# A change to a kernel

A Trainium2 kernel in raw Bass. Each change is traced through the code before it is run; then its result is given, and at the end why.

## The inputs

From the reference program:

~~~python
D_MODEL = 1024
BATCH = 1
SEQ = 1024
DEPTH = 1
SSM_GROUP = 16
SSM_STATE = 64
SSM_WIDTH = D_MODEL // 2
SSM_GROUPS = SSM_WIDTH // SSM_GROUP
HEAD_DIM = 64
ATTN_PATTERNS = ((128, 1), (512, 4), (2048, 16))
N_PATTERNS = len(ATTN_PATTERNS)
HEADS_PER_PATTERN = (D_MODEL // 2) // HEAD_DIM
N_ATTN_HEADS = N_PATTERNS * HEADS_PER_PATTERN
ATTN_WIDTH = N_ATTN_HEADS * HEAD_DIM
ATTN_OUT = HEADS_PER_PATTERN * HEAD_DIM
BLOCK = 128
N_IN = SSM_WIDTH + 3 * ATTN_WIDTH + 2 * D_MODEL
D_FF = 2816
CONV_WIDTH = 3
EPS = 1e-6
kernel_name = "hybrid_s5_dilated_attn_convffn"
_drawn_inputs = setup_inputs
def setup_inputs(seed: int = 0) -> dict:
    key = jax.random.key(seed)
    ks = jax.random.split(key, 24)
    f32 = jnp.float32
    def nrm(k, shape, scale):
        return jax.random.normal(k, shape, f32) * scale
    gp = (DEPTH, SSM_GROUPS, SSM_STATE)
    return {
        'x': nrm(ks[0], (BATCH, SEQ, D_MODEL), 1.0),
        'norm_mix_g': 1.0 + nrm(ks[1], (DEPTH, D_MODEL), 0.02),
        'w_in': nrm(ks[2], (DEPTH, D_MODEL, N_IN), D_MODEL ** -0.5),
        'ssm_lambda_re': -0.5 * jnp.exp(nrm(ks[3], gp, 0.05)),
        'ssm_lambda_im': jnp.broadcast_to(jnp.pi * jnp.arange(SSM_STATE, dtype=f32), gp) + nrm(ks[4], gp, 0.01),
        'ssm_log_dt': jax.random.uniform(ks[5], (DEPTH, SSM_GROUPS), f32, math.log(1e-3), math.log(1e-1)),
        'ssm_b_re': nrm(ks[6], (DEPTH, SSM_GROUPS, SSM_STATE, SSM_GROUP), (2 * SSM_GROUP) ** -0.5),
        'ssm_b_im': nrm(ks[7], (DEPTH, SSM_GROUPS, SSM_STATE, SSM_GROUP), (2 * SSM_GROUP) ** -0.5),
        'ssm_c_re': nrm(ks[8], (DEPTH, SSM_GROUPS, SSM_GROUP, SSM_STATE), SSM_STATE ** -0.5),
        'ssm_c_im': nrm(ks[9], (DEPTH, SSM_GROUPS, SSM_GROUP, SSM_STATE), SSM_STATE ** -0.5),
        'ssm_d': nrm(ks[10], (DEPTH, SSM_WIDTH), 1.0),
        'glu_w_val': nrm(ks[11], (DEPTH, SSM_WIDTH, D_MODEL), SSM_WIDTH ** -0.5),
        'glu_w_gate': nrm(ks[12], (DEPTH, SSM_WIDTH, D_MODEL), SSM_WIDTH ** -0.5),
        'q_norm_g': 1.0 + nrm(ks[13], (DEPTH, HEAD_DIM), 0.02),
        'k_norm_g': 1.0 + nrm(ks[14], (DEPTH, HEAD_DIM), 0.02),
        'w_attn_up': nrm(ks[15], (DEPTH, ATTN_OUT, D_MODEL), ATTN_OUT ** -0.5),
        'w_out': nrm(ks[16], (DEPTH, D_MODEL, D_MODEL), D_MODEL ** -0.5),
        'norm_ffn_g': 1.0 + nrm(ks[17], (DEPTH, D_MODEL), 0.02),
        'ffn_w_gate': nrm(ks[18], (DEPTH, D_MODEL, D_FF), D_MODEL ** -0.5),
        'ffn_w_up': nrm(ks[19], (DEPTH, D_MODEL, D_FF), D_MODEL ** -0.5),
        'ffn_conv_w': nrm(ks[20], (DEPTH, CONV_WIDTH, D_FF), CONV_WIDTH ** -0.5),
        'ffn_conv_b': nrm(ks[21], (DEPTH, D_FF), 0.01),
        'ffn_w_down': nrm(ks[22], (DEPTH, D_FF, D_MODEL), D_FF ** -0.5),
    }
def setup_inputs(seed=0):
    import zlib
    import numpy as np
    out = dict(_drawn_inputs(seed))
    spreads = {}
    factors = {'norm_mix_g': 6.747,
     'ssm_lambda_re': 8.0,
     'ssm_lambda_im': 2.804,
     'ssm_log_dt': 2.904,
     'ssm_b_re': 3.929,
     'ssm_b_im': 3.977,
     'ssm_c_re': 3.93,
     'ssm_c_im': 4.009,
     'q_norm_g': 8.0,
     'k_norm_g': 8.0,
     'norm_ffn_g': 3.701,
     'ffn_conv_b': 8.0}
    for name, (base, spread) in spreads.items():
        noise = np.random.default_rng([zlib.crc32(name.encode()), seed]).standard_normal(out[name].shape)
        drawn = base * np.exp(spread * noise) if base else spread * noise
        out[name] = __import__('jax').numpy.asarray(drawn.astype(out[name].dtype))
    for name, factor in factors.items():
        out[name] = (out[name] * factor).astype(out[name].dtype)
    return out
~~~

## The kernel

This version passes the check below. Parts that the changes do not touch are left out, as marked.

~~~python
from contextlib import ExitStack
import numpy as np
import concourse.bass as bass
from concourse import mybir
F32 = mybir.dt.float32
F32R = mybir.dt.float32r
ALU = mybir.AluOpType
ACT = mybir.ActivationFunctionType
P = 128
T = 1024
D = 1024
KC = D // P
HT = 512
DH = 64
HEADS = 8
HP = HEADS // 2
DIL = (1, 4, 16)
NPAT = len(DIL)
# ... lines 19 to 49 left out
        self.eng, self.sem, self.base, self.n = eng, sem, 0, 0
    def link(self, ins):
        self.n += 1
        ins.then_inc(self.sem, 1)
        self.eng.wait_ge(self.sem, self.base + self.n)
# ... lines 55 to 60 left out
def bass_hybrid_block(nc, xT, wblocks, wup, masks, consts, gmix, gffn, gqk, lam, bmat, cmat, dsk, cw, smallc, out):
    ctx = ExitStack()
    with ctx:
        def sem(name):
            return ctx.enter_context(nc.semaphore(name))
# ... lines 66 to 69 left out
        o_scr = nc.dram_tensor("o_scr", [HP, P, T], F32).ap()
# ... lines 71 to 118 left out
        with ExitStack() as s:
# ... lines 120 to 127 left out
            run_n = sb("run_n", [P, T])
            run_z = sb("run_z", [P, T])
            num = sb("num", [P, T])
            ab_h0 = sb("ab_h0", [P, 2, HT])
            t_num = sb("t_num", [P, 2, HT])
            t_z = sb("t_z", [P, HT])
# ... lines 134 to 136 left out
        with ExitStack() as s:
            sb = tensors(s)
            sb("over_a", [P, 9 * T + T + 2 * T + 4 * T + 4 * HT + HT])
            mask = [sb(f"mask{g}", [P, 2, 256]) for g in range(NPAT)]
# ... lines 141 to 157 left out
            ab = (ab_h0, ab_h1)
# ... lines 159 to 225 left out
            sb("over_t2", [P, 2 * T])
            dhi0 = sb("dhi0", [P, T], F32R)
            dlo0 = sb("dlo0", [P, T], F32R)
            x1r = sb("x1r", [P, KC, T])
            osb = sb("osb", [P, KC // 2, T])
            fhi = sb("fhi", [P, 2, T], F32R)
            flo = sb("flo", [P, 2, T], F32R)
            ff = sb("ff", [P, NF, T])
        dhi, dlo = (dhi0, whi[1]), (dlo0, wlo[1])
        stat = [hx[:], rtmp[:].rearrange("p a g k -> p (a g k)")]
        bank = [ctx.enter_context(nc.psum_tensor(f"bank{i}", [P, HT], F32)) for i in range(8)]
        b_proj, b_nb, b_s, b_t, b_o = bank[0:2], bank[2], bank[3:5], bank[5], bank[6:8]
        loaded = [sem(f"loaded{i}") for i in range(2)]
        hi_done, lo_done = sem("hi_done"), sem("lo_done")
        groups = sem("groups")
        gm_in, gq_in, gqk_done, xadd_done, gpre = (sem(x) for x in ("gm_in", "gq_in", "gqk_done", "xadd_done", "gpre"))
        const_in, cst_in, small_in, lam_in, x_in = sem("const_in"), sem("cst_in"), sem("small_in"), sem("lam_in"), [sem(f"x_in{i}") for i in range(KC)]
        dve_c, act_c, pool_c, waits = sem("dve_c"), sem("act_c"), sem("pool_c"), sem("waits")
        xsq_done, rs_done, ssx_done = sem("xsq_done"), sem("rs_done"), sem("ssx_done")
        prep_a, prep_b = sem("prep_a"), sem("prep_b")
        rot_done, rt_out = sem("rot_done"), sem("rt_out")
        rq_done, rden_done = sem("rq_done"), sem("rden_done")
        pev, sq_done, ss_done, rn_done, nrm_done = (sem(x) for x in ("pev", "sq_done", "ss_done", "rn_done", "nrm_done"))
        vt_done, vev_done = sem("vt_done"), sem("vev_done")
        s_done, smx_done, exp_done, t_done, tev, pv_done = (sem(x) for x in ("s_done", "smx_done", "exp_done", "t_done", "tev", "pv_done"))
# ... lines 251 to 257 stand in the diff
        zb_out = [sem(f"zb_out{i}") for i in range(2)]
        bc_in, tb_done, gt_done, gp_done = sem("bc_in"), sem("tb_done"), sem("gt_done"), sem("gp_done")
        tr_done, w1_done, kt_done, m_in = (sem(x) for x in ("tr_done", "w1_done", "kt_done", "m_in"))
        u_in, rt_in, v_done, state_done, y_done, y_ev, y_out = (
            sem(x) for x in ("u_in", "rt_in", "v_done", "state_done", "y_done", "y_ev", "y_out"))
        mm_zero = sem("mm_zero")
        y_in, ydu, yg_done, ysplit_hi, ysplit = [sem(f"y_in{i}") for i in range(HP)], sem("ydu"), sem("yg_done"), sem("ysplit_hi"), sem("ysplit")
        sga_done, sgt_done, zb_in, z_done = (sem(x) for x in ("sga_done", "sgt_done", "zb_in", "z_done"))
        zs_hi, zs_lo = sem("zs_hi"), sem("zs_lo")
        t2_done, kt_ev, ln_done = sem("t2_done"), sem("kt_ev"), sem("ln_done")
        xr_in = [sem(f"xr_in{i}") for i in range(2)]
        x1_done, x1_out = sem("x1_done"), sem("x1_out")
        hx_done, hhi_done, h_lo = sem("hx_done"), sem("hhi_done"), sem("h_lo")
        cv_done, gelu_done, ff_done = (sem(x) for x in ("cv_done", "gelu_done", "ff_done"))
        gs_done, tap_done = sem("gs_done"), sem("tap_done")
        tsc_done, tadd_done, thi_done, tlo_done = (sem(x) for x in ("tsc_done", "tadd_done", "thi_done", "tlo_done"))
        t_in = [sem(f"t_in{i}") for i in range(2)]
        pair_in = [sem(f"pair_in{i}") for i in range(2)]
        hi_p, lo_p, prod = sem("hi_p"), sem("lo_p"), sem("prod")
        copied, cdone, s_added = sem("copied"), sem("cdone"), sem("s_added")
        ff_out, ff_in = [sem(f"ff_out{i}") for i in range(2)], [sem(f"ff_in{i}") for i in range(2)]
        acc_done = sem("acc_done")
        fs_lo, down_used, tile_done = sem("fs_lo"), sem("down_used"), sem("tile_done")
        x1r_in, out_ready, out_done = sem("x1r_in"), sem("out_ready"), sem("out_done")
        def fbank(p, w, h):
            return bank[4 * (1 - p) + 2 * w + h][:]
# ... lines 284 to 302 left out
        def natural(ap, g, h):
            dil = DIL[g]
            v = ap.rearrange("p (i r) -> p r i", r=dil)
            return half(ap, h).rearrange("p (r i) -> p r i", r=1) if dil == 1 else v[:, h * dil // 2:(h + 1) * dil // 2, :]
        def split2(ap, g):
            dil = DIL[g]
            return ap.rearrange("p (r i) -> p r i", r=1 if dil == 1 else dil // 2)
# ... lines 310 to 325 left out
        def _(sp_):
# ... lines 327 to 337 left out
            for g in range(NPAT):
# ... lines 339 to 373 left out
            sp_.wait_ge(pool_dma, 16 * HP)
            for q in range(HP - 1):
                if q == 2:
                    sp_.wait_ge(osplit, 1)
                sp_.dma_start(o_st[:, q % 2, :], o_scr[q]).then_inc(o_in[q], 16)
            load(B_E1 + 3, wup[1], 1, HT)
            sp_.wait_ge(o_ready, 2 * HP)
# ... lines 381 to 505 left out
        def _(pool):
            chain = Chain(pool, pool_c)
            def lo(n, par, cols=1024):
                pool.wait_ge(hi_done, n + 1)
                pool.tensor_tensor(wlo[par][:, 0:cols], raw[par][:, 0:cols], whi[par][:, 0:cols].bitcast(F32),
                                   ALU.subtract).then_inc(lo_done, 1)
            link, tt = chain.link, pool.tensor_tensor
            def cmul(dr, di, ar, ai, br, bi, tmp):
                link(tt(dr, ar, br, ALU.mult))
                link(tt(tmp, ai, bi, ALU.mult))
                link(tt(dr, dr, tmp, ALU.subtract))
                link(tt(di, ai, br, ALU.mult))
                link(tt(tmp, ar, bi, ALU.mult))
                link(tt(di, di, tmp, ALU.add))
            def ssm_powers():
                pool.wait_ge(prep_a, 2)
                link(tt(pr[:, 8], pr[:, 7], pr[:, 7], ALU.mult))
                link(pool.tensor_scalar(er[:, 1], pr[:, 8], -2.0, 1.0, ALU.mult, ALU.add))
# ... lines 524 to 535 left out
            def ssm_ratio():
                lr, li = lam_s[:, 0], lam_s[:, 1]
                pool.wait_ge(rden_done, 1)
                link(pool.tensor_scalar(pr[:, 9], er[:, 1], -1.0, None, ALU.add))
                link(tt(pr[:, 10], pr[:, 9], lr, ALU.mult))
                link(tt(pr[:, 11], ei[:, 1], li, ALU.mult))
                link(tt(pr[:, 10], pr[:, 10], pr[:, 11], ALU.add))
# ... lines 543 to 545 left out
                link(tt(pr[:, 11], pr[:, 11], pr[:, 9], ALU.subtract))
# ... lines 547 to 557 left out
            def seeds(hp):
                pool.wait_ge(prep_b, 2)
                pool.wait_ge(rt_out, 32 * hp + 1)
                chain.link(pool.tensor_copy(rt0[:, :, :, 1], seed[:, bass.ds(RSTEP * hp, RB)]))
# ... lines 562 to 573 left out
            def tb_table(it):
# ... lines 575 to 578 left out
                chain.link(pool.tensor_tensor(tb[:], cr, b0, ALU.mult))
                chain.link(pool.tensor_tensor(ttmp[:, :, 0:CH], ci, b1, ALU.mult))
                chain.link(pool.tensor_tensor(tb[:], tb[:], ttmp[:, :, 0:CH], ALU.add))
                pool.sem_inc(tb_done, 1)
            def c_table(it, dst, x, y, lo_, n, done):
# ... lines 584 to 586 left out
                chain.link(pool.tensor_tensor(dst[:], cr, c0, ALU.mult))
                chain.link(pool.tensor_tensor(ttmp[:, :, 0:n], ci, c1, ALU.mult))
                chain.link(pool.tensor_tensor(dst[:], dst[:], ttmp[:, :, 0:n], ALU.add))
                pool.sem_inc(done, 1)
            def g_table(it):
                c_table(it, gg, g_a, g_b, 0, CH + 1, gt_done)
            def gp_table(it):
                c_table(it, gp, g_c, g_d, 1, CH, gp_done)
            def qk_scale(n, g, b, gi):
                pool.wait_ge(rn_done, 4 * n + gi + 1)
                pool.wait_ge(pev, 2 * (b + gi // 2) + gi % 2 + 1)
                dst = by_residue((qn if gi < 2 else kn)[g][:, :], g, gi % 2)
                src = rn[:, gi % 2, :].rearrange("p (i r) -> p i r", r=DIL[g])
                pool.tensor_tensor(dst, dst, src, ALU.mult).then_inc(nrm_done, 1)
            def first():
                pool.memset(rt0[:, :, 0, 0], 1.0)
                pool.memset(rt0[:, :, 1, 0], 0.0)
                pool.sem_inc(rt_out, 1)
                pool.dma_start(cws[:], cw).then_inc(pool_dma, 16)
                pool.memset(er[:, 0], 1.0)
                pool.memset(ei[:, 0], 0.0)
                lo(0, 0)
                lo(1, 1)
                ssm_powers()
                ssm_ratio()
                lo(2, 0)
                ssm_tables()
# ... lines 614 to 619 stand in the diff
                    if n is not None and j % 4 == 0:
                        k = j // 4 + 1
# ... lines 622 to 638 stand in the diff
                    if n is None and j == 0:
                        lo(B_E1, 0)
                        pool.wait_ge(prep_b, 2)
                        tb_table(0)
                    if n is None and j == 4:
# ... lines 644 to 652 stand in the diff
            stage_a(pool, first, slot, ublock)
            def e1(it, last=False):
                b = B_E1 + 4 * it
                lo(b + 1, 1, HT)
                lo(b + 2, 0)
                if not last:
                    pool.wait_ge(kt_done, it + 1)
                    tb_table(it + 1)
                lo(b + 3, 1, HT)
                lo(b + 4, 0)
                if not last:
                    pool.wait_ge(y_done, 2 * it + 2)
                    g_table(it + 1)
                    gp_table(it + 1)
            lo(B_E1 + 2, 0, HT)
            lo(B_E1 + 3, 1, HT)
            pool.wait_ge(kt_done, 1)
            tb_table(1)
            lo(B_E1 + 4, 0)
            pool.wait_ge(y_done, 2)
            g_table(1)
            gp_table(1)
            with pool.Fori(1, 3) as it:
                chain.enter(it - 1, 9)
                e1(it)
            chain.leave(2)
            e1(3, last=True)
            pool.sem_inc(z_done, 2)
            with pool.Fori(0, KC) as m:
                chain.enter(m, 2)
# ... lines 683 to 685 left out
                for h in range(2):
                    pool.wait_ge(sga_done, 2 * m + h + 1)
                    pool.wait_ge(t2_done, 2 * m + h + 3)
                    chain.link(pool.tensor_tensor(t2[:, h, :], t2[:, h, :], sg2[:, h, :], ALU.mult))
                    pool.tensor_tensor(half(zt[:, m, :], h), t2[:, h, :], half(zb2[:], h), ALU.add).then_inc(z_done, 1)
            chain.leave(KC)
            def add_squares(k, p):
                pool.wait_ge(xsq_done, KC + 2 * k + 2)
                pool.wait_ge(acc_done, k)
                pool.tensor_tensor(ssq[:], ssq[:], sqb1[:, p, :], ALU.add).then_inc(acc_done, 1)
# ... lines 696 to 706 left out
            def rest(i, u, u_par):
                pool.wait_ge(hi_p, SLOTS * u + i)
                pool.tensor_tensor(piece[i][1], weights(u_par)[i], piece[i][0].bitcast(F32), ALU.subtract).then_inc(lo_p, 1)
# ... lines 710 to 717 left out
            def lo_down(n, par):
                pool.wait_ge(hi_done, n + 1)
                pool.tensor_tensor(dlo[par][:], raw[par][:], dhi[par][:].bitcast(F32), ALU.subtract).then_inc(lo_done, 1)
# ... lines 721 to 724 left out
        def _(pe):
            def mm3(ps, par, w0, k_list, hi, lo_, h, start, stop):
                for k in k_list:
                    c = w0(k)
                    a, b, x, y = whi[par][:, c:c + P], wlo[par][:, c:c + P], half(hi[:, k, :], h), half(lo_[:, k, :], h)
                    nc.tensor.matmul(ps, a, x, start=start and k == k_list[0], stop=False)
                    nc.tensor.matmul(ps, a, y, start=False, stop=False)
                    last = nc.tensor.matmul(ps, b, x, start=False, stop=stop and k == k_list[-1])
# ... lines 733 to 737 left out
            def sum_squares(n, gi):
                pe.wait_ge(sq_done, 4 * n + gi + 1)
                nc.tensor.matmul(b_nb[:], blk_ones, sq[:, gi % 2, :], start=True, stop=True).then_inc(ss_done, 1)
            def first():
# ... lines 742 to 744 left out
                for k in range(KC + LAG):
# ... lines 746 to 761 left out
                    if k == KC - 1:
                        pe.wait_ge(xadd_done, KC - 1)
                        for h, bk in enumerate((b_t, b_nb)):
# ... lines 765 to 789 left out
            def slot(n, g, b, a, ag, hp):
                par0 = {0: 0, 1: 1, 2: 0}.get(g)
                for j in range(12):
                    if n is None and j < 4:
                        quarter(B_U3, 1, j)
                    if n is None and j in GB0_STEPS:
                        quarter(B_E1, 0, GB0_STEPS.index(j))
                    if n is not None:
# ... lines 798 to 806 left out
                    if a is not None:
                        if j in (0, 1):
                            if j == 0:
                                pe.wait_ge(m_read, 2 * a + 1)
# ... lines 811 to 814 left out
                            for c in range(4):
                                last = nc.tensor.transpose(b_nb[:, c * P:(c + 1) * P], vt[:, (4 * j + c) * P:(4 * j + c + 1) * P], ident)
                            last.then_inc(vt_done, 1)
                    if n is not None and j in (2, 4, 6, 8):
# ... lines 819 to 824 left out
                    if a is not None and j in (9, 11):
                        h = (j - 9) // 2
                        pe.wait_ge(stat_done, 2 * a + h + 1)
                        if h:
                            pe.wait_ge(m_read, 2 * a + 2)
                        elif n is not None:
                            pe.wait_ge(ln_done, 4 * n + 4)
                        for s_ in range(4):
                            last = nc.tensor.transpose(b_nb[:, s_ * P:(s_ + 1) * P], stat[h][:, s_ * P:(s_ + 1) * P], ident)
                        last.then_inc(mt_done, 1)
                    if a is not None and j in (10, 11):
                        h = j - 10
                        if h:
                            pe.wait_ge(d_read, 2 * a + 2)
# ... lines 839 to 843 left out
                    if a is not None:
# ... lines 845 to 870 left out
                        if 2 <= j < 10:
                            s_ = j - 2
                            pe.wait_ge(exp_done, 8 * a + s_ + 1)
                            if s_ == 0:
                                pe.wait_ge(d_read, 2 * a + 1)
# ... lines 876 to 912 left out
            def chunk_outputs(it):
# ... lines 914 to 916 left out
                for sub in range(2):
                    for q4 in range(4):
                        gl = 4 * sub + q4
                        ps = bank[4 + sub][:, q4 * P:(q4 + 1) * P]
                        nc.tensor.matmul(ps, mm_[:, gl], uu[:, gl], start=True, stop=False)
                        nc.tensor.matmul(ps, gg[:, gl, 1:].rearrange("p n c -> p (n c)"), ww[:, gl], start=False, stop=False)
                        last = nc.tensor.matmul(ps, gp[:, gl].rearrange("p n c -> p (n c)"), wt[:, gl], start=False, stop=True)
# ... lines 924 to 930 left out
            def up(m, par, h):
                pe.wait_ge(zb_done, 2 * m + h + 1)
                mm3(bank[2 + h][:], par, cols, range(HP), ohi, olo, h, True, True).then_inc(groups, 1)
            def e1(it):
                for p in range(2):
# ... lines 936 to 950 left out
                    up(m, 1, 0)
                    up(m, 1, 1)
# ... lines 953 to 956 left out
            pe.wait_ge(d_read, 2 * 12 + 1)
# ... lines 958 to 963 left out
            for p in range(2):
                ready(B_E1 + 2 + p)
                up(p, p, 0)
                if p == 0:
                    pe.wait_ge(gpre, 2 * 1 + 1)
                up(p, p, 1)
# ... lines 970 to 1013 left out
            def ffn_chunk(ps, w, h, k):
                a, b, x, y = ffn_mm(w, h, k)
                nc.tensor.matmul(ps, a, x, start=k == 0, stop=False)
                nc.tensor.matmul(ps, a, y, start=False, stop=False)
                last = nc.tensor.matmul(ps, b, x, start=False, stop=k == KC - 1)
# ... lines 1019 to 1085 left out
            def down(idx, par, start=False, stop=False, free=None):
                ready(B_D + idx)
                for c in range(2):
                    pe.wait_ge(fs_lo, 2 * idx + c + 1)
                    for m in range(4):
                        for h in range(2):
# ... lines 1092 to 1099 left out
                            x, y, ps = half(fhi[:, c, :], h), half(flo[:, c, :], h), dbank(m, h)[:]
                            nc.tensor.matmul(ps, dhi[par][:, r], x, start=start and c == 0, stop=False)
                            nc.tensor.matmul(ps, dhi[par][:, r], y, start=False, stop=False)
                            last = nc.tensor.matmul(ps, dlo[par][:, r], x, start=False, stop=stop and c == 1)
# ... lines 1104 to 1106 left out
            for mh in range(2):
                i0 = 11 * mh
                down(i0, mh, start=True, free=mh)
                with pe.Fori(0, 4) as j:
                    for q in range(2):
                        down(i0 + 1 + 2 * j + q, (mh + 1 + q) % 2)
                down(i0 + 9, (mh + 1) % 2)
                down(i0 + 10, mh, stop=True)
        @block.scalar
        def _(act):
# ... lines 1117 to 1119 left out
            chain = Chain(act, act_c)
# ... lines 1121 to 1140 left out
            def rms(rs, banks, n):
                for h in range(2):
                    act.wait_ge(ssx_done, n + h + 1)
                    chain.link(act.activation(half(rs[:], h), banks[h][:], ACT.Ln, scale=1.0 / D, bias=epsc))
# ... lines 1145 to 1151 left out
            def rnorm(n, gi, free):
# ... lines 1153 to 1155 left out
                act.activation(rn[:, gi % 2, :], b_nb[:], ACT.Ln, scale=1.0 / DH, bias=epsc).then_inc(ln_done, 1)
# ... lines 1157 to 1163 left out
            def first():
# ... lines 1165 to 1168 left out
                rms(rs0, (b_t, b_nb), 0)
# ... lines 1170 to 1175 left out
                pass
            def reciprocal_z(hp, ag, h):
                nz = natural(run_z[:, :], ag, h)
                act.wait_ge(z_sum, 2 * hp + h + 1)
                chain.link(act.activation(nz, nz, ACT.Ln))
                act.activation(nz, nz, ACT.Exp, scale=-1.0).then_inc(rz_done, 1)
            def slot(n, g, b, a, ag, hp):
                for j in range(12):
                    if n is not None and j % 2 and j < 8:
                        square(n, g, b, j // 2)
                    if a is not None and 2 <= j < 10:
                        s_ = j - 2
                        act.wait_ge(t_done, 8 * a + s_ + 1)
                        src, dst = (x.rearrange("p (h q) -> p h q", h=2)[:, :, keys(ag, s_):] for x in (b_t[:], ptr[:, s_ % 2, :]))
                        act.activation(dst, src, ACT.Copy).then_inc(tev, 1)
                    if n is not None and j in (2, 4, 6, 8):
                        rnorm(n, (j - 2) // 2, True)
                    if a is not None and j in (0, 2, 4, 6):
                        act.wait_ge(smx_done, 4 * a + j // 2 + 1)
                        for s_ in (j, j + 1):
                            s0 = keys(ag, s_)
                            for x in range(2):
                                last = act.activation(sp[:, s_ % 4, x, s0:], sp[:, s_ % 4, x, s0:], ACT.Exp,
                                                      bias=negm[:, s_, x:x + 1], accum_out=den[:, s_, x:x + 1])
                            last.then_inc(exp_done, 1)
                    if a is not None and j == 8 and hp < HP - 1:
# ... lines 1202 to 1211 stand in the diff
                act.activation(half(zb[p][:], h), half(zb[p][:], h), ACT.Sigmoid).then_inc(sg_done, 1)
            def e1(it, first=False, last=False):
                if first:
                    act.wait_ge(u_out, 16 * HP + 1)
                else:
                    act.wait_ge(y_out, 16 * CH * it)
                for sub in range(2):
                    act.wait_ge(tr_done, 2 * it + sub + 1)
                    v = bank[4 + sub][:].rearrange("p (g s) -> p g s", s=P)
                    r = slice(4 * sub, 4 * sub + 4)
                    act.activation(w1[:, r], v, ACT.Copy)
                    act.activation(w1p[:, r, 0:NST], v[:, :, NST:], ACT.Copy)
                    act.activation(w1p[:, r, NST:], v[:, :, 0:NST], ACT.Copy, scale=-1.0).then_inc(w1_done, 1)
                if not first:
                    sigmoid_b(it, 0, 0)
                act.wait_ge(kt_done, it + 1)
                act.activation(kt[:, 0:4], bank[6][0:GC, :].rearrange("p (g s) -> p g s", s=P), ACT.Copy)
                act.activation(kt[:, 4:8], bank[7][0:GC, :].rearrange("p (g s) -> p g s", s=P), ACT.Copy).then_inc(kt_ev, 1)
                if first:
                    for h in range(2):
                        sigmoid_b(0, 1, h)
                else:
                    sigmoid_b(it, 0, 1)
                act.wait_ge(kt_ev, it + 1)
                if first:
                    act.wait_ge(mm_zero, 1)
# ... lines 1238 to 1257 left out
            reciprocal_z(HP - 1, NPAT - 1, 1)
# ... lines 1259 to 1387 left out
        def _(dve):
            V = nc.vector
            chain = Chain(dve, dve_c)
            link = chain.link
            TT = V.tensor_tensor
            def hi(n, par, cols=1024, need=None):
                dve.wait_ge(loaded[par], 16 * ring_use(n, par))
                if need is not None:
                    dve.wait_ge(groups, need)
                V.tensor_copy(whi[par][:, 0:cols], raw[par][:, 0:cols]).then_inc(hi_done, 1)
# ... lines 1398 to 1401 left out
            dve.sem_inc(m_read, 1)
            dve.sem_inc(d_read, 1)
# ... lines 1404 to 1418 left out
            link(V.tensor_scalar(pr[:, 3], pr[:, 2], 1.0 / two_pi, big, ALU.mult, ALU.add))
            link(V.tensor_scalar(pr[:, 3], pr[:, 3], -big, None, ALU.add))
            link(V.scalar_tensor_tensor(pr[:, 4], pr[:, 3], -c1, pr[:, 2], ALU.mult, ALU.add))
            link(V.scalar_tensor_tensor(pr[:, 4], pr[:, 3], -c2, pr[:, 4], ALU.mult, ALU.add))
            link(V.tensor_scalar(pr[:, 4], pr[:, 4], 3.1415925, -3.1415925, ALU.min, ALU.max))
            V.tensor_scalar(pr[:, 5], pr[:, 4], 0.5, None, ALU.mult).then_inc(prep_b, 1)
            link(TT(pr[:, 2], lr, lr, ALU.mult))
            link(TT(pr[:, 3], li, li, ALU.mult))
            link(TT(pr[:, 2], pr[:, 2], pr[:, 3], ALU.add))
            V.reciprocal(pr[:, 3], pr[:, 2]).then_inc(rden_done, 1)
            dve.wait_ge(gq_in, 16)
            V.tensor_scalar(gq[:, 0:1], gq[:, 0:1], gq[:, 1:2], DH ** -0.5, ALU.mult, ALU.mult).then_inc(gqk_done, 1)
            hi(0, 0)
            dve.wait_ge(gm_in, 16)
            for k in range(KC):
                dve.wait_ge(hhi_done, k + 1)
                V.scalar_tensor_tensor(hlo[:, k, :], x0[:, k, :], gm[:, k:k + 1], hhi[:, k, :].bitcast(F32),
                                       ALU.mult, ALU.subtract).then_inc(h_lo, 1)
                if k == 0:
                    hi(1, 1)
                    continue
                dve.wait_ge(xsq_done, k + 1)
                if k > 1:
                    dve.wait_ge(xadd_done, k - 1)
                acc = utmp[:].rearrange("p j k -> p (j k)")
                TT(acc, acc, (sq, rn)[k % 2][:].rearrange("p a t -> p (a t)"), ALU.add).then_inc(xadd_done, 1)
            hi(2, 0, need=2)
            def evict_u(hp, n, h):
                dve.wait_ge(groups, 2 * n + h + 1)
                if h == 0:
                    dve.wait_ge(u_out, 16 * hp + 1)
                TT(utmp[:].rearrange("p j k -> p k j")[:, h * NCH // 2:(h + 1) * NCH // 2, :],
# ... lines 1451 to 1484 stand in the diff
                if ag == NPAT - 1:
                    dve.sem_inc(z_sum, 1)
            def gate_in(it, p, h, bk=None):
                dve.wait_ge(groups, 2 * (B_E1 + (4 * it + 2 * p if not isinstance(it, int) or it else p)) + h + 1)
                if not isinstance(it, int) or it:
                    dve.wait_ge(zb_out[p], 16 * it)
                TT(half(zb[p][:], h), (bk or bank[h])[:], half(rs0[:], h), ALU.mult).then_inc(gpre, 1)
            def evict(g, b, gi, ps):
                dve.wait_ge(groups, 2 * (b + gi // 2) + gi % 2 + 1)
                dst = (qn[g], kn[g], vt)[gi // 2]
                src, rs = (x.rearrange("p (i r) -> p i r", r=DIL[g]) for x in (ps[:], half(rs0[:], gi % 2)))
                TT(by_residue(dst[:, :], g, gi % 2), src, rs, ALU.mult).then_inc(pev, 1)
            def first():
                dve.wait_ge(rs_done, 2)
                evict(0, 0, 0, b_proj[0])
                evict(0, 0, 1, b_proj[1])
                hi(3, 1, need=4)
                evict(0, 0, 2, b_s[0])
                evict(0, 0, 3, b_s[1])
                evict(0, 0, 4, b_o[0])
                evict(0, 0, 5, b_o[1])
                dve.wait_ge(prep_b, 2)
                dve.wait_ge(const_in, 16 * 2)
            def slot(n, g, b, a, ag, hp):
                par0 = {0: 0, 1: 1, 2: 0}.get(g)
                for j in range(12):
                    if n is not None and j % 4 == 0:
                        k = j // 4
                        hi(b + k + 1, (par0 + k + 1) % 2, need=2 * (b + k))
                    if a is not None and j < 2:
                        dve.wait_ge(vt_done, 2 * a + j + 1)
                        V.tensor_copy(vv[ag][:, 4 * j:4 * j + 4, :].rearrange("p c d -> p (c d)"), b_nb[:]).then_inc(vev_done, 1)
                    if a is not None and j in (0, 2, 4, 6):
                        if j == 0:
                            dve.wait_ge(mask_in[ag], 16 * (hp + 1))
                        dve.wait_ge(s_done, 4 * a + j // 2 + 1)
                        dve.sem_inc(waits, 1)
                        dve.wait_ge(h_lo, KC)
                        for s_ in (j, j + 1):
                            s0 = keys(ag, s_)
                            for x in range(2):
                                last = V.tensor_tensor_reduce(out=sp[:, s_ % 4, x, s0:], in0=b_s[x][:, 256 * (s_ % 2) + s0:256 * (s_ % 2) + 256],
                                                              in1=mask[ag][:, x, s0:], scale=1.0, scalar=-3e38, op0=ALU.add, op1=ALU.max,
# ... lines 1528 to 1535 stand in the diff
                        evict_u(hp, B_U3, j // 2 - 1)
                    if n is None and j == 4:
                        hi(B_E1 + 1, 1, need=2 * B_E1)
                    if a is not None and j in (8, 9):
                        h = j - 8
                        dve.wait_ge(exp_done, 8 * a + 4 * h + 4)
                        for i, x in enumerate((negm, den)):
                            last = V.tensor_copy(half(stat[h], i).rearrange("p (s h d) -> p s h d", h=2, d=DH),
                                                 x[:, 4 * h:4 * h + 4, :].unsqueeze(3).broadcast_to([P, 4, 2, DH]))
                        last.then_inc(stat_done, 1)
                    if g == 2 and j == 11 and hp < HP - 1:
                        hi(b + 4, 0, need=2 * (b + 3))
                    if n is None and j >= 10:
# ... lines 1549 to 1555 stand in the diff
                        link(V.tensor_copy(ohi[:, q, :], o_st[:, q % 2, :]))
                        TT(olo[:, q, :], o_st[:, q % 2, :], ohi[:, q, :].bitcast(F32), ALU.subtract).then_inc(osplit, 1)
                    hi(B_E1 + 2, 0, HT, need=2 * (B_E1 + 1))
            stage_a(dve, first, slot, ublock)
            dve.wait_ge(o_ready, 2 * HP)
            link(V.tensor_copy(ohi[:, HP - 1, :], num[:]))
            TT(olo[:, HP - 1, :], num[:], ohi[:, HP - 1, :].bitcast(F32), ALU.subtract).then_inc(osplit, 1)
            dve.wait_ge(osplit, HP)
            V.memset(mm_[:], 0.0).then_inc(mm_zero, 1)
            link(V.memset(zz[:, :, 0], 0.0))
            def gated(it, p, block):
                for h in range(2):
                    m = 2 * it + p
                    dve.wait_ge(sg_done, 2 * m + h + 3)
                    dve.wait_ge(groups, 2 * block + h + 1)
                    TT(half(zb[p][:], h), bank[2 + h][:], half(zb[p][:], h), ALU.mult).then_inc(zb_done, 1)
            def rotate(it):
                dve.wait_ge(rt_in, 32 * (it + 1))
                for sub in range(2):
                    dve.wait_ge(v_done, 2 * it + sub + 1)
                    r = slice(4 * sub, 4 * sub + 4)
                    v0, v1 = (bank[4 + 2 * sub + i][:].rearrange("p (g k) -> p g k", k=NCH) for i in range(2))
                    TT(ww[:, r], v0, rt[:, r, 0, 1:], ALU.mult)
                    link(TT(wt[:, r], v1, rt[:, r, 1, 1:], ALU.mult))
                    link(TT(ww[:, r], ww[:, r], wt[:, r], ALU.add))
            def scan(it):
                for gl in range(GB):
                    d = mag8[:].rearrange("p (b g) -> p b g", g=GB)[:, it][:, gl:gl + 1]
                    last = V.tensor_tensor_scan(zz[:, gl, 1:], d.broadcast_to([P, NCH - 1]), ww[:, gl, 0:NCH - 1], 0.0, ALU.mult, ALU.add)
# ... lines 1585 to 1587 left out
            def y_du(q):
                dve.wait_ge(y_in[q], 32)
                V.scalar_tensor_tensor(yraw[:, q, :], uraw[:, q, :], dsk_s[:, q:q + 1], yraw[:, q, :], ALU.mult, ALU.add).then_inc(ydu, 1)
            def y_lo(q):
                dve.wait_ge(ysplit_hi, q + 1)
                TT(ylo[:, q, :], gt[:, q % 2, :], yhi[:, q, :].bitcast(F32), ALU.subtract).then_inc(ysplit, 1)
# ... lines 1594 to 1618 left out
            with dve.Fori(1, 3) as it:
                chain.enter(it - 1, 5)
                e1(it)
            chain.leave(2)
# ... lines 1623 to 1629 left out
            def z_lo(k):
                dve.wait_ge(zs_hi, k + 1)
                TT(hlo[:, k, :], zt[:, k, :], hhi[:, k, :].bitcast(F32), ALU.subtract).then_inc(zs_lo, 1)
# ... lines 1633 to 1654 left out
            for m in range(KC):
# ... lines 1656 to 1663 left out
                for h in range(2):
                    dve.wait_ge(groups, G_F + 2 * m + h + 1)
                    TT(half(x1[:, m % XR, :], h), bank[2 * (m % 2) + h][:], half(xin[:, m % 2, :], h), ALU.add).then_inc(x1_done, 1)
# ... lines 1667 to 1669 left out
                V.scalar_tensor_tensor(quarter_of(m, 1), x1[:, m % XR, :].rearrange("p (h t) -> p h t", h=2), gf[:, m:m + 1],
                                       quarter_of(m, 0).bitcast(F32), ALU.mult, ALU.subtract).then_inc(h_lo, 1)
            link(V.memset(gbuf[:, :, 0:2], 0.0))
            def t_adds(c):
                dve.wait_ge(tsc_done, c + 1)
                b11, b12, b21, b22 = (tbuf[c % 2][:, i, h * HT:(h + 1) * HT] for i in range(2) for h in range(2))
                link(TT(b22, b22, b12, ALU.subtract))
                link(TT(b12, b12, b11, ALU.subtract))
                link(TT(b11, b11, b22, ALU.add))
                TT(b21, b21, b11, ALU.subtract).then_inc(tadd_done, 1)
            def t_lo(c):
                dve.wait_ge(thi_done, c + 1)
                for i in range(2):
                    last = TT(tlo[:, 2 * i:2 * i + 2, c, :], tbuf[c % 2][:, i, :].rearrange("p (h t) -> p h t", h=2),
                              thi[:, 2 * i:2 * i + 2, c, :].bitcast(F32), ALU.subtract)
                last.then_inc(tlo_done, 1)
            def s_adds(i2, p, first=False):
# ... lines 1687 to 1693 left out
                TT(st[:, S_1], w["A21"], w[I_A22], ALU.add).then_inc(s_added, 1)
                TT(st[:, S_3], w[I_A11], w["A21"], ALU.subtract).then_inc(s_added, 1)
                dve.wait_ge(s_added, 4 * u + 1)
                TT(st[:, S_2], st[:, S_1], w[I_A11], ALU.subtract).then_inc(s_added, 1)
                dve.wait_ge(s_added, 4 * u + 3)
                TT(st[:, S_4], w[I_A12], st[:, S_2], ALU.subtract).then_inc(s_added, 1)
            def conv(f2, p):
                w = conv_w(f2, p)
                dve.wait_ge(tap_done, 2 * f2 + p + 1)
                link(V.scalar_tensor_tensor(cv[:], gbuf[:, p, 1:T + 1], w[:, 1:2], cv[:], ALU.mult, ALU.add))
                V.scalar_tensor_tensor(cv[:], gbuf[:, p, 0:T], w[:, 0:1], cv[:], ALU.mult, ALU.add).then_inc(cv_done, 1)
# ... lines 1705 to 1720 left out
            def finish_unit(i2, p):
# ... lines 1722 to 1724 left out
                TT(up_t[:, 0], up_t[:, 0], pbank(I_A22), ALU.add).then_inc(cdone, 1)
# ... lines 1726 to 1728 left out
            def unit(i2, p, first=False, last=False):
# ... lines 1730 to 1740 left out
                TT(g[0], s1_t[:], pbank(I_A12), ALU.add).then_inc(cdone, 1)
# ... lines 1742 to 1744 left out
                TT(up_t[:, 0], s1_t[:], pbank(I_S2), ALU.add).then_inc(cdone, 1)
# ... lines 1746 to 1753 left out
                TT(g[1], up_t[:, 0], up_t[:, 1], ALU.add).then_inc(cdone, 1)
# ... lines 1755 to 1758 left out
                TT(g[1], g[1], pbank(I_S4), ALU.add).then_inc(cdone, 1)
# ... lines 1760 to 1763 left out
                TT(up_t[:, 0], up_t[:, 0], pbank(I_S3), ALU.add).then_inc(cdone, 1)
                dve.wait_ge(cdone, SLOTS * u + N_U3)
                TT(up_t[:, 1], up_t[:, 0], up_t[:, 1], ALU.add).then_inc(cdone, 1)
            def hi_down(n, par):
                dve.wait_ge(loaded[par], 16 * ring_use(n, par))
                V.tensor_copy(dhi[par][:], raw[par][:]).then_inc(hi_done, 1)
            def fsplit(idx, j2, c, first=False):
# ... lines 1771 to 1773 left out
                link(V.tensor_copy(fhi[:, c, :], src))
                TT(flo[:, c, :], src, fhi[:, c, :].bitcast(F32), ALU.subtract).then_inc(fs_lo, 1)
            def down(idx, j2, par, arrived):
# ... lines 1777 to 1800 left out
            with dve.Fori(1, NU // 2 - 1) as i2:
                chain.enter(i2 - 1, 6)
                for p in range(2):
                    unit(i2, p)
            chain.leave(NU // 2 - 2)
# ... lines 1806 to 1808 left out
            for mh in range(2):
                i0 = 11 * mh
                with dve.Fori(0, 5) as j:
                    chain.enter(j, 4)
                    for q in range(2):
                        down(i0 + 2 * j + q, 2 * j + q + 1, (mh + q + 1) % 2, ((q + 1) % 2, 32 * (j + q + 1)))
                chain.leave(5)
# ... lines 1816 to 1820 left out
                for m in range(4):
# ... lines 1822 to 1825 left out
                    for h in range(2):
                        if mh:
                            dve.wait_ge(out_done, 64)
                        TT(half(osb[:, m, :], h), dbank(m, h)[:], half(x1r[:, 4 * mh + m, :], h), ALU.add).then_inc(out_ready, 1)
                if mh == 0:
                    fsplit(11, 0, 1)
def bias_tables():
    i = np.arange(1, NPAT * HEADS + 1, dtype=np.float32)
    slopes = np.exp2(-8.0 * i / (NPAT * HEADS)).astype(np.float32).reshape(HEADS, NPAT).T
    q, k = np.arange(P)[:, None], np.arange(2 * P)[None, :]
    delta = q + P - k
    out = np.empty((NPAT, HEADS, P, 2 * P), np.float32)
# ... lines 1838 to 1844 left out
    return np.ascontiguousarray(out.reshape(NPAT, HP, 2, P, 2 * P).transpose(0, 1, 3, 2, 4))
# ... lines 1846 to 1848 left out
def kernel(**inputs):
# ... lines 1850 to 1853 left out
    aw = NPAT * HEADS * DH
    u_b = blocks(w_in[:, :SSM_W])
    qkv = blocks(w_in[:, SSM_W:SSM_W + 3 * aw]).reshape(3, NPAT, HP, P, D)
# ... lines 1857 to 1862 left out
    for hp in range(HP - 1):
# ... lines 1864 to 1910 left out
~~~

## The check

Each version is built for the chip and then run in the instruction-level simulator with its race detector on. The run must end, and the outputs must be finite and agree with the reference within bounds. A version can fail by a data race, a semaphore race, a deadlock, NaN or inf, wrong values, a read of memory that it has not written, or a refusal by the build. The simulator fills memory that was never written with NaN and refuses most reads of bytes that still belong to an earlier tile. The race detector takes semaphore waits and drains, with what follows from them, as order. Queue order serves between TensorE's matmuls and transposes, except in the row-tile case below; on another engine it does not order a compute instruction's write after an earlier compute instruction's read, whatever the distance. It also counts as data races, when nothing orders them, two engines on one PSUM bank and 32-partition quadrant, reads included; two matmuls from different row tiles of one tiling mode into one bank and quadrant; and two Pool instructions in which different Q7 cores both read or both write the same 16 partitions, the cores being counted from each operand's start partition. A wait on an engine's compute instruction covers its earlier compute instructions. Most reads of SBUF or PSUM bytes last written under another tensor's name are refused, padding included.

## Change 1, to the kernel above

~~~diff
--- before.py
+++ after.py
@@ -251,7 +251,7 @@
         mask_in = [sem(f"mask_in{g}") for g in range(NPAT)]
         mt_done, dt_done, m_read, d_read, ab_exp, merged, stat_done = (
             sem(x) for x in ("mt_done", "dt_done", "m_read", "d_read", "ab_exp", "merged", "stat_done"))
-        z_sum, rz_done = sem("z_sum"), sem("rz_done")
+        z_sum, rz_done, ab_in = sem("z_sum"), sem("rz_done"), sem("ab_in")
         o_ready, pool_dma, u_out = sem("o_ready"), sem("pool_dma"), sem("u_out")
         o_in, osplit = [sem(f"o_in{i}") for i in range(HP - 1)], sem("osplit")
         sg_done, zb_done = sem("sg_done"), sem("zb_done")
@@ -614,6 +614,19 @@
                 lo(3, 1)
                 for gi in range(4):
                     qk_scale(0, 0, 0, gi)
+            def rescale(ag, hp, h):
+                nm = natural(num[:, :], ag, h)
+                pool.wait_ge(ab_exp, hpc(hp, ag) + h + 1)
+                chain.link(pool.tensor_tensor(nm, nm, split2(ab[h][:, 0, :], ag), ALU.mult))
+            def weigh(a, ag, hp, h):
+                nm = natural(num[:, :], ag, h)
+                pool.wait_ge(d_read, 2 * a + h + 2)
+                pool.tensor_tensor(nm, nm, split2(t_num[:, h, :], ag), ALU.add).then_inc(merged, 1)
+            def normalise(ag, hp, h):
+                nm = natural(num[:, :], ag, h)
+                pool.wait_ge(merged, hpc(hp, ag) + h + 3)
+                pool.wait_ge(rz_done, 2 * hp + h + 1)
+                pool.tensor_tensor(nm, nm, natural(run_z[:, :], ag, h), ALU.mult).then_inc(o_ready, 1)
             def slot(n, g, b, a, ag, hp):
                 par0 = {0: 0, 1: 1, 2: 0}.get(g)
                 for j in range(12):
@@ -622,17 +635,20 @@
                         lo(b + k, (par0 + k) % 2)
                     if n is not None and j in (3, 5, 7, 9):
                         qk_scale(n, g, b, (j - 3) // 2)
+                    if a and ag == 0 and j == 0:
+                        weigh(a - 1, 2, hp - 1, 1)
+                        normalise(2, hp - 1, 1)
+                        pool.wait_ge(o_ready, 2 * hp)
+                        pool.dma_start(o_scr[hp - 1], num[:]).then_inc(pool_dma, 16)
                     if a is not None and ag > 0 and j in (10, 11):
                         h = j - 10
-                        nm = natural(num[:, :], ag, h)
-                        pool.wait_ge(ab_exp, hpc(hp, ag) + h + 1)
-                        chain.link(pool.tensor_tensor(nm, nm, split2(ab[h][:, 0, :], ag), ALU.mult))
-                        pool.wait_ge(d_read, 2 * a + h + 2)
-                        pool.tensor_tensor(nm, nm, split2(t_num[:, h, :], ag), ALU.add).then_inc(merged, 1)
-                        if ag == NPAT - 1:
-                            pool.wait_ge(merged, hpc(hp, ag) + h + 3)
-                            pool.wait_ge(rz_done, 2 * hp + h + 1)
-                            pool.tensor_tensor(nm, nm, natural(run_z[:, :], ag, h), ALU.mult).then_inc(o_ready, 1)
+                        rescale(ag, hp, h)
+                        if ag == 1 or n is None or h == 0:
+                            weigh(a, ag, hp, h)
+                        if ag == 2 and n is None:
+                            normalise(ag, hp, h)
+                        elif ag == 2 and h:
+                            normalise(ag, hp, 0)
                     if ag == 0 and j == 11 and hp < HP - 1:
                         seeds(hp)
                         rotations(1, 16)
@@ -644,9 +660,6 @@
                         lo(B_E1 + 1, 1)
                         g_table(0)
                         gp_table(0)
-                if n is not None and ag == NPAT - 1:
-                    pool.wait_ge(o_ready, 2 * hp + 2)
-                    pool.dma_start(o_scr[hp], num[:]).then_inc(pool_dma, 16)
             def hpc(hp, ag):
                 return 4 * hp + 2 * (ag - 1)
             pool.sem_inc(merged, 2)
@@ -1202,10 +1215,12 @@
                         act.dma_start(mask[ag][:], masks[ag, hp + 1]).then_inc(mask_in[ag], 16)
                     if a is not None and ag and j >= 10:
                         h = j - 10
-                        act.wait_ge(m_read, 2 * a + h + 2)
+                        act.wait_ge(ab_in, 4 * hp + 2 * (ag - 1) + h + 1)
                         act.activation(ab[h][:], ab[h][:], ACT.Exp).then_inc(ab_exp, 1)
-                        if ag == NPAT - 1 and (n is not None or h == 0):
-                            reciprocal_z(hp, ag, h)
+                        if ag == NPAT - 1 and h:
+                            reciprocal_z(hp, ag, 0)
+                    if a and ag == 0 and j == 1:
+                        reciprocal_z(hp - 1, NPAT - 1, 1)
             stage_a(act, first, slot, ublock)
             def sigmoid_b(it, p, h):
                 act.wait_ge(gpre, 4 * it + 2 * p + h + 1)
@@ -1451,34 +1466,41 @@
                    b_proj[h][:].rearrange("p (k j) -> p k j", j=CH), half(rs0[:], h).rearrange("p (k j) -> p k j", j=CH),
                    ALU.mult).then_inc(pev, 1)
             def ublock(hp, n):
-                for h in range(2):
-                    evict_u(hp, n, h)
+                a = 3 * hp + 1
+                merge_psum(a, 1, hp, 1)
+                evict_u(hp, n, 0)
+                merge_z(a, 1, hp, 1)
+                evict_u(hp, n, 1)
             def merge_max(a, ag, hp, h):
                 dve.wait_ge(mt_done, 2 * a + h + 1)
-                nn, ps, new = natural(run_n[:, :], ag, h), split2(b_nb[:], ag), split2(t_z[:], ag)
+                nn, ps = natural(run_n[:, :], ag, h), split2(b_nb[:], ag)
                 if ag == 0:
-                    if h == 0:
-                        dve.wait_ge(pool_dma, 16 * (hp + 1))
                     V.tensor_copy(nn, ps).then_inc(m_read, 1)
                     return
+                down, up = (split2(ab[h][:, i, :], ag) for i in range(2))
                 dve.wait_ge(merged, 4 * hp + 2 * (ag - 1) + h + 1)
                 dve.wait_ge(m_read, 2 * a + h + 1)
-                link(TT(new, ps, nn, ALU.min))
-                TT(split2(ab[h][:, 0, :], ag), new, nn, ALU.subtract)
-                TT(split2(ab[h][:, 1, :], ag), new, ps, ALU.subtract).then_inc(m_read, 1)
-                dve.wait_ge(m_read, 2 * a + h + 2)
-                link(V.tensor_copy(nn, new))
-            def merge_sums(a, ag, hp, h):
+                link(TT(up, nn, ps, ALU.subtract))
+                TT(nn, nn, ps, ALU.min).then_inc(m_read, 1)
+                link(V.tensor_scalar(down, up, -1.0, 0.0, ALU.mult, ALU.min))
+                V.tensor_scalar(up, up, 0.0, None, ALU.min).then_inc(ab_in, 1)
+            def merge_psum(a, ag, hp, h):
                 nm, nz = natural(num[:, :], ag, h), natural(run_z[:, :], ag, h)
                 dve.wait_ge(pv_done, 8 * a + 4 * h + 4)
                 dve.wait_ge(dt_done, 2 * a + h + 1)
                 if ag == 0:
+                    if h == 0:
+                        dve.wait_ge(pool_dma, 16 * (hp + 1))
                     V.tensor_copy(nm, split2(b_o[h][:], ag))
                     V.tensor_copy(nz, split2(b_t[:], ag)).then_inc(d_read, 1)
                     return
                 dve.wait_ge(ab_exp, 4 * hp + 2 * (ag - 1) + h + 1)
                 TT(t_num[:, h, :], b_o[h][:], ab[h][:, 1, :], ALU.mult)
                 TT(t_z[:], b_t[:], ab[h][:, 1, :], ALU.mult).then_inc(d_read, 1)
+            def merge_z(a, ag, hp, h):
+                if ag == 0:
+                    return
+                nz = natural(run_z[:, :], ag, h)
                 link(TT(nz, nz, split2(ab[h][:, 0, :], ag), ALU.mult))
                 dve.wait_ge(d_read, 2 * a + h + 2)
                 link(TT(nz, nz, split2(t_z[:], ag), ALU.add))
@@ -1528,8 +1550,14 @@
                                                               accum_out=mx[:, s_ % 2, x:x + 1])
                         link(last)
                         V.tensor_scalar(negm[:, j:j + 2, :], mx[:], -1.0, None, ALU.mult).then_inc(smx_done, 1)
+                    if a and (ag < 2 or n is None) and j == 0:
+                        merge_psum(a - 1, (ag + 2) % 3, hp - (ag == 0), 1)
+                    if a is not None and j == 11:
+                        merge_psum(a, ag, hp, 0)
                     if n is not None and j % 2:
                         evict(g, b, j // 2, b_proj[j // 2 % 2])
+                    if a and (ag < 2 or n is None) and j == 1:
+                        merge_z(a - 1, (ag + 2) % 3, hp - (ag == 0), 1)
                     if n is None and j == 0:
                         hi(B_E1, 0, need=2 * B_U3)
                     if n is None and j in (2, 4):
@@ -1549,7 +1577,11 @@
                         gate_in(0, 0, j - 10)
                     if a is not None and j >= 10:
                         merge_max(a, ag, hp, j - 10)
-                        merge_sums(a, ag, hp, j - 10)
+                    if a is not None and j == 11:
+                        merge_z(a, ag, hp, 0)
+                        if n is None:
+                            merge_psum(a, ag, hp, 1)
+                            merge_z(a, ag, hp, 1)
                 if n is None:
                     for q in range(HP - 1):
                         dve.wait_ge(o_in[q], 16)
~~~

### Trace

1. The diff in order.
   - `ab_in` is a new semaphore.
   - Pool's merge becomes `rescale` (waits `ab_exp`), `weigh` (waits `d_read`, raises `merged`) and `normalise` (waits `merged` and `rz_done`, raises `o_ready`).
   - For `ag == 2` with a following projection, half 1 of `weigh` and `normalise`, plus the `o_scr` DMA, move to step 0 of the next slot.
   - ScalarE waits on `ab_in` instead of `m_read`. Its half-1 reciprocal moves to step 1 of the next slot.
   - VectorE's `ublock` gains the half-1 merge of pattern 1.
   - `merge_max` is rewritten without `t_z`, and its `pool_dma` wait moves.
   - `merge_sums` splits into `merge_psum` (banks `b_o[h]`, `b_t`) and `merge_z` (`run_z`). Half 1 is deferred.

2. Does every half get merged exactly once? Indices follow a = 3·hp + ag.
   - a=0: half 0 at j=11, half 1 in slot a=1 through `merge_psum(a - 1, (ag + 2) % 3, ...)`, which gives pattern 0, same hp.
   - a=1: half 1 in `ublock`, where `a = 3 * hp + 1`. Slot a=2 has `n` set and ag=2, so the guard `ag < 2 or n is None` skips it.
   - a=2: half 1 in slot a=3, as pattern 2 with hp−1.
   - a=10: no `ublock` term is needed, because the last slot has `n is None` and takes it at j=0. a=11 does both halves at j=11.
   - `if a` excludes a=0. The body of `stage_a` is left out, but `hi(b + 4, ...)` at g=2 and `evict_u(hp, B_U3, ...)` in the last slot fit this order.
   - `d_read` ends at 1 + 24 = 25, matching `pe.wait_ge(d_read, 2 * 12 + 1)`.

3. Is the new `merge_max` arithmetic right? `run_n` holds negated maxima, so the new value is min(nn, ps). `up` first holds nn − ps, and `down` = min(−(nn − ps), 0) = new − nn. Then `up` = min(nn − ps, 0) = new − ps. Both match the removed lines. The subtraction has one SBUF and one PSUM input, which the Trainium skill's PSUM page permits; the `tensor_scalar` operands are all SBUF.

4. Is it ordered inside? `link(TT(up, nn, ps, ...))` completes before `nn` is overwritten. The in-place min raises `m_read`, and neither later instruction reads `b_nb`. `down` is linked before `up` is rewritten, and `ab_in` covers both. ScalarE's count `4 * hp + 2 * (ag - 1) + h + 1` is 1, 2, 3, 4 for hp=0 and 13..16 for hp=3, one increment each.

5. Can `merge_max` at ag=0 overwrite `run_n` too early now that `pool_dma` is gone? Only VectorE touches `run_n`. PE waited `m_read >= 2 * a + 1` at j=0 before issuing the transposes behind `mt_done`, so every earlier access is covered. The num/run_z writes that needed the DMA wait have it in `merge_psum` at h=0. For hp=1 it is 32: the `cws` load and the hp=0 output. Half 1 is written later on the same engine, after that wait.

6. Can the deferred reads meet PE in a bank? Half 0 at j=11 reads `b_o[0]` and `b_t`. PE's half-1 denominator transpose waits `d_read >= 2 * a + 2`. Half 1 is read in the following slot or, for pattern 1 at hp 0 to 2, in `ublock` before it (a=11's in its own slot); the following slot's first P transpose waits `d_read >= 2 * a + 1`, meaning all earlier halves. For a=1 that is 3 = 1 + 2. The PV lines are left out, but PV consumes `ptr`, which ScalarE copies only after that transpose, so `b_o` is behind the same wait.

7. Are `ab`, `t_num` and `t_z` reused safely? Before overwriting `ab[h]`, VectorE waits `merged >= 4 * hp + 2 * (ag - 1) + h + 1`. `merged` starts at 2. At hp=1, ag=1, h=1 the target is 6, namely 2 + 4, so the deferred `weigh(2, 2, 0, 1)` is included. At ag=2, h=0 the target is 7, which includes half 0 of pattern 1. `weigh` waited `d_read`, so VectorE's own reads of `ab[h][:, 1]` are covered too, and `merge_z` reads are linked. `t_num[:, h]` follows the same chain. `t_z` is written by half 1 only after the linked half-0 `merge_z`, and `merge_max` between them no longer uses `t_z`.

8. `natural` raises a subtler question: halves of dilations 4 and 16 are different token sets. Half 0 of pattern 2 has t mod 16 < 8, which overlaps both halves of pattern 1. Does `rescale(2, hp, 0)` follow `weigh` of pattern 1 half 1? Its `ab_exp` target implies only `merged >= 4hp + 3`, one short. But Pool's later `lo` in the ag=2 slot feeds PE. `groups` for those blocks is awaited by VectorE's `evict` before j=10, and `ab_in` and `ab_exp` follow from there. In the last slot Pool's linked `tb_table(0)` waits on later Pool instructions, which covers the `weigh`. Ordered on both paths.

9. The same crossing for `run_z`: pattern 1 half 0 reads both halves of pattern 0's plain copies. `dt_done` of a=1 follows PE's wait for `d_read` 3, hence both copies. Pattern 1 to 2 is linked. ScalarE's half-0 reciprocal beside VectorE's half-1 `merge_z` uses disjoint residues of pattern 2.

10. Deadlock at a=1: Pool stops in `weigh(a, 1, hp, 1)` at j=11 for `d_read` 2a+3. VectorE delivers it first in `ublock`, needing `pv_done`, `dt_done` and ScalarE's half-1 Exp. PE's `dt_done` needs `d_read` 2a+2, already raised at VectorE's j=11. The next block's `lo` was issued at Pool's j=8. No cycle.

11. Deadlock at a=3: Pool at j=0 issues `lo(b + 1)`, then waits `d_read` 7 and `rz_done` 2. VectorE's j=0 part is the softmax, whose scores depend on `qk_scale` finished in the previous slot, followed by `merge_psum`. At j=1 the `evict` needs block b, whose `lo` preceded; then `merge_z` raises `z_sum` to 2. ScalarE's j=1 `square` needs only that eviction, then the reciprocal raises `rz_done`. Pool's DMA follows `o_ready >= 2`, and VectorE needs it only at j=11.

12. Last slot: Pool at j=10 waits `rz_done` 7 before `rescale` of half 1. ScalarE j=11 runs Exp half 1 on `ab_in`, then the reciprocal on `z_sum` 7. VectorE j=11 gives half-0 `merge_psum`, `merge_max(1)` (target `merged` 16 = 2 + 14, all of pattern 1), `merge_z(0)`, and then half 1 on `ab_exp` 16. None wants Pool's later work. The half-1 reciprocal remains after the loop in `reciprocal_z(HP - 1, NPAT - 1, 1)`; some lines before it are left out. The old code placed it at the same spot with the same Pool wait.

13. `normalise` targets: hp=0, half 0 wants `merged` 5 = 2 + 2 + 1; half 1 wants 6. `o_ready` totals 8, and `pool_dma` totals 64, matching SP.

14. Weighing: no fault was found. The riskiest new access is VectorE's late read of `b_t` and `b_o[1]` in the next slot, closed by PE's `pe.wait_ge(d_read, 2 * a + 1)`; next is the crossing of step 8. The forecast is a pass, with residual risk in unseen `stage_a` and PV lines.

Verdict before the run: it passes the check (chance of passing: 85 in 100).

### Result

The version passed the check. It also gave the right result on a Trainium2 chip.

## Why change 1 passed

A near version deadlocked:

~~~text
DeadlockException: Deadlock detected!
simulate(): machine quiescent with 47 timeline(s) still parked — deadlock:
  core 0 I-10692: parked on SemWait { wait: SyncWait { sync_type: semaphore, id: 142, ant_name: Some("s_done"), wait_mode: sem_ge_imm, wait_value: Some(47), wait_reg: None }, receive_overhead_ns: 11 }
  core 0 I-1372: parked on SemWait { wait: SyncWait { sync_type: semaphore, id: 154, ant_name: Some("d_read"), wait_mode: sem_ge_imm, wait_value: Some(23), wait_reg: None }, receive_overhead_ns: 35 }
[cut]
~~~

From that version to this one:

~~~diff
--- before.py
+++ after.py
@@ -1551,5 +1551,5 @@
                         link(last)
                         V.tensor_scalar(negm[:, j:j + 2, :], mx[:], -1.0, None, ALU.mult).then_inc(smx_done, 1)
-                    if a and ag < 2 and j == 0:
+                    if a and (ag < 2 or n is None) and j == 0:
                         merge_psum(a - 1, (ag + 2) % 3, hp - (ag == 0), 1)
                     if a is not None and j == 11:
@@ -1557,5 +1557,5 @@
                     if n is not None and j % 2:
                         evict(g, b, j // 2, b_proj[j // 2 % 2])
-                    if a and ag < 2 and j == 1:
+                    if a and (ag < 2 or n is None) and j == 1:
                         merge_z(a - 1, (ag + 2) % 3, hp - (ag == 0), 1)
                     if n is None and j == 0:
~~~

The weak place is pattern 1's deferred half 1. `merge_psum` reads `b_o[1]` and `b_t` late and raises `d_read`, so each half must be taken once by `ublock` or by the next slot. For hp 0 to 2 `ublock` takes it (`a = 3 * hp + 1`). For a=10 the next slot is the last one, with `n is None` and `ag == 2`; there `(ag < 2 or n is None)` supplies it at j=0, and `merge_z` at j=1.

The near version has only `ag < 2`, so a=10's half 1 is skipped. `d_read` is then 1 + 20 + 1 = 22. In slot 11 PE waits `2 * a + 1` = 23, and Pool's `weigh` of that half, at j=11 of slot 10, waits for the same value (20 + 1 + 2); I-1372 is likely one of these. VectorE runs on to j=4 and waits `s_done` at 44 + 2 + 1 = 47, as the message shows. Its own next `d_read`, a=11's half 0, stands at j=11, behind that wait, so nothing can move.

The deciding rule, from the code, is that the increments before each wait must reach its value. With the guard the count is 23 by then, and 25 at the end. The pass and the correct chip run agree with this.

The trace in hindsight. The forecast was right. Step 2 decided it: it assigned a=10's half 1 to the last slot's j=0 and recounted `d_read` as 1 + 24 = 25; the near run fails exactly where that term is missing. 

Step 2 rested on the left-out `stage_a`, taking it that `ublock` is not called for hp=3; the near version's wait stuck at 23 supports this, since such a call would have supplied the half. Step 6 rested on left-out PV lines, and step 12 on left-out lines before the final `reciprocal_z`. The pass settles these for the simulator's order, and the chip run gave the right result.

To carry over. When half of a merge is deferred to a later slot, list for every slot, the last one included, which call takes it, and recount its semaphore up to each wait before the final total.
